# A change to a kernel

A Trainium2 kernel in Tile. Each change is traced through the code before it is run; then its result is given, and at the end why.

## The inputs

From the reference program:

~~~python
D_MODEL = 1024
BATCH = 1
SEQ = 1024
DEPTH = 1
N_META = 16
GRID_W = 64
HEAD_DIM = 128
N_Q_HEADS = 8
N_KV_HEADS = 2
Q_GROUP = N_Q_HEADS // N_KV_HEADS
Q_WIDTH = N_Q_HEADS * HEAD_DIM
KV_WIDTH = N_KV_HEADS * HEAD_DIM
RNN_WIDTH = D_MODEL
RNN_BLOCKS = 8
RNN_BLOCK = RNN_WIDTH // RNN_BLOCKS
CONV_W = 4
CONV_PAD_L = CONV_W // 2
CONV_PAD_R = CONV_W - 1 - CONV_PAD_L
RG_C = 8.0
ROPE_THETA = 10000.0
ROPE_AXIS_DIM = HEAD_DIM // 2
ROPE_PAIRS = ROPE_AXIS_DIM // 2
Q_BLOCK = 128
D_FF = ((8 * D_MODEL + 3 * 256 - 1) // (3 * 256)) * 256
IN_WIDTH = Q_WIDTH + 2 * KV_WIDTH + 2 * RNN_WIDTH + 2 * D_MODEL
EPS = 1e-6
kernel_name = 'hybrid_rglru_axial_gqa_encoder_block'
_drawn_inputs = setup_inputs
def setup_inputs(seed: int = 0) -> dict:
    key = jax.random.key(seed)
    ks = jax.random.split(key, 20)
    f32 = jnp.float32
    def nrm(k, shape, fan_in):
        return jax.random.normal(k, shape, f32) * (fan_in ** -0.5)
    x = jax.random.normal(ks[0], (BATCH, SEQ, D_MODEL), f32)
    meta_tokens = jax.random.normal(ks[1], (N_META, D_MODEL), f32)
    norm1_g = 1.0 + 0.05 * jax.random.normal(ks[2], (DEPTH, D_MODEL), f32)
    w_in = nrm(ks[3], (DEPTH, D_MODEL, IN_WIDTH), D_MODEL)
    conv_w = nrm(ks[4], (DEPTH, CONV_W, RNN_WIDTH), CONV_W)
    conv_b = 0.02 * jax.random.normal(ks[5], (DEPTH, RNN_WIDTH), f32)
    rg_wa = nrm(ks[6], (DEPTH, 2, RNN_BLOCKS, RNN_BLOCK, RNN_BLOCK), RNN_BLOCK)
    rg_ba = 0.02 * jax.random.normal(ks[7], (DEPTH, 2, RNN_WIDTH), f32)
    rg_wx = nrm(ks[8], (DEPTH, 2, RNN_BLOCKS, RNN_BLOCK, RNN_BLOCK), RNN_BLOCK)
    rg_bx = 0.02 * jax.random.normal(ks[9], (DEPTH, 2, RNN_WIDTH), f32)
    a_c = jax.random.uniform(ks[10], (DEPTH, 2, RNN_WIDTH), f32, 0.9, 0.999)
    s = a_c ** (1.0 / RG_C)
    rg_lambda = jnp.log(s) - jnp.log1p(-s)
    q_norm_g = 1.0 + 0.05 * jax.random.normal(ks[11], (DEPTH, HEAD_DIM), f32)
    k_norm_g = 1.0 + 0.05 * jax.random.normal(ks[12], (DEPTH, HEAD_DIM), f32)
    w_out = nrm(ks[13], (DEPTH, D_MODEL, D_MODEL), D_MODEL)
    norm2_g = 1.0 + 0.05 * jax.random.normal(ks[14], (DEPTH, D_MODEL), f32)
    w_ffn_in = nrm(ks[15], (DEPTH, D_MODEL, 2 * D_FF), D_MODEL)
    w_ffn_out = nrm(ks[16], (DEPTH, D_FF, D_MODEL), D_FF)
    return {'x': x, 'meta_tokens': meta_tokens, 'norm1_g': norm1_g, 'w_in': w_in,
            'conv_w': conv_w, 'conv_b': conv_b, 'rg_wa': rg_wa, 'rg_ba': rg_ba,
            'rg_wx': rg_wx, 'rg_bx': rg_bx, 'rg_lambda': rg_lambda,
            'q_norm_g': q_norm_g, 'k_norm_g': k_norm_g, 'w_out': w_out,
            'norm2_g': norm2_g, 'w_ffn_in': w_ffn_in, 'w_ffn_out': w_ffn_out}
def setup_inputs(seed=0):
    import zlib
    import numpy as np
    out = dict(_drawn_inputs(seed))
    spreads = {}
    factors = {'meta_tokens': 2.69, 'rg_ba': 41.979, 'rg_bx': 27.751, 'q_norm_g': 8.0, 'k_norm_g': 8.0}
    for name, (base, spread) in spreads.items():
        noise = np.random.default_rng([zlib.crc32(name.encode()), seed]).standard_normal(out[name].shape)
        drawn = base * np.exp(spread * noise) if base else spread * noise
        out[name] = __import__('jax').numpy.asarray(drawn.astype(out[name].dtype))
    for name, factor in factors.items():
        out[name] = (out[name] * factor).astype(out[name].dtype)
    return out
~~~

## The kernel

This version passes the check below. Parts that the changes do not touch are left out, as marked.

~~~python
import math
from itertools import chain
from contextlib import ExitStack, nullcontext
import concourse.bass as bass
import concourse.tile as tile
from concourse import mybir
from concourse._compat import with_exitstack
F32 = mybir.dt.float32
F32R = mybir.dt.float32r
F16 = mybir.dt.float16
BF16 = mybir.dt.bfloat16
AF = mybir.ActivationFunctionType
ALU = mybir.AluOpType
AX = mybir.AxisListType
ENG = mybir.EngineType
PSUM = bass.MemoryType.PSUM
D = 1024
T = 1024
NM = 16
NK = T + NM
HD = 128
NH = 8
NKV = 2
NB = 8
DFF = 2816
NF = DFF // 128
EPS = 1e-6
C0 = NM + 512
PG = 4 * C0
KC = 348
KLO = T + 128
KPAIR = KLO + T
COL_Q, COL_K, COL_XR, COL_GR, COL_GA, COL_GM = 0, 1024, 1536, 2560, 3584, 4608
N_PAGES = 15
N_T4 = 12
N_T2 = 10
N_EARLY = 4
KEEP = 5
# ... lines 39 to 63 left out
):
    nc = tc.nc
    V, S, G, PE, SP = nc.vector, nc.scalar, nc.gpsimd, nc.tensor, nc.sync
# ... lines 67 to 72 left out
    dram = ctx.enter_context(tc.tile_pool(name="dram", bufs=1, space=bass.MemoryType.DRAM))
    const = ctx.enter_context(tc.tile_pool(name="const", bufs=1))
    pages = ctx.enter_context(tc.tile_pool(name="pages", bufs=N_PAGES))
    small = ctx.enter_context(tc.tile_pool(name="small", bufs=4))
    rawp = ctx.enter_context(tc.tile_pool(name="rawp", bufs=3))
    small.tile([128, 24], F32, bufs=1, name="shift")
    def page(shape, dtype, name):
        return pages.tile(shape, dtype, tag="pg", name=name)
    def raw_tile(shape):
        return rawp.tile(shape, F32, tag="raw", name="raw")
    def f32(ap):
        return ap.bitcast(F32)
    def split(src, hi, lo, eng=None, behind=(None, None)):
        with tc.issue_after(behind[0].ins) if behind[0] else nullcontext():
            S.activation(out=hi, in_=src, func=AF.Copy)
        with tc.issue_after(behind[1].ins) if behind[1] else nullcontext():
            return (eng or V).tensor_tensor(out=lo, in0=src, in1=f32(hi), op=ALU.subtract)
    def mm3(ps, terms):
        n = len(terms)
        for k, (lh, ll, rh, rl) in enumerate(terms):
            PE.matmul(out=ps, lhsT=lh, rhs=rh, start=(k == 0), stop=False)
            PE.matmul(out=ps, lhsT=lh, rhs=rl, start=False, stop=False)
            PE.matmul(out=ps, lhsT=ll, rhs=rh, start=False, stop=(k == n - 1))
    ident = const.tile([128, 128], F32, name="ident")
    SP.dma_start(out=ident, in_=ident_in)
    ones = const.tile([1, 128], F32, name="ones")
    V.memset(ones, 1.0)
    mask = const.tile([1, 3 * KC - NK], F32, name="mask")
    V.memset(mask, -1e30)
    q_d = [dram.tile([HD, T], F32, name=f"q_d{h}") for h in range(NH)]
    rm_d = [dram.tile([128, T], F32, name=f"rm_d{b}") for b in range(NB)]
    mix_d = dram.tile([KEEP, 128, T], F32, name="mix_d")
    eps = const.tile([128, 1], F32, name="eps")
    V.memset(eps, EPS)
    def rstd_steps(sq_sum, n, count, tag, out, scale=1.0):
        k = sq_sum.shape[1]
        v, sd, r, e = (small.tile([128, 4], F32, tag=tag + nm, name=tag + nm)[:n, :k] for nm in ("v", "s", "r", "e"))
        S.activation(out=sd, in_=sq_sum, func=AF.Sqrt, scale=1.0 / count, bias=eps[:n])
        V.tensor_scalar(out=v, in0=sq_sum, scalar1=-0.5 * scale / count, scalar2=-0.5 * scale * EPS, op0=ALU.mult, op1=ALU.add)
        yield
        V.reciprocal(out=r, in_=sd)
# ... lines 114 to 122 left out
    def rstd(*a):
        out = []
        for _ in rstd_steps(*a[:4], out, *a[4:]):
            pass
        return out[0]
    def norm_rows(rows, n, gain, y):
        ss = small.tile([128, 1], F32, name="ss")
        S.activation(out=y, in_=rows, func=AF.Square, accum_out=ss[:n])
        r = rstd(ss[:n], n, D, "n")
        V.scalar_tensor_tensor(out=y, in0=rows, scalar=r, in1=gain[:n], op0=ALU.mult, op1=ALU.mult)
    def real(c):
        return NM if c == 0 else 0
    kv_pool = tc.tile_pool(name="kv", bufs=1)
    kvp = kv_pool.__enter__()
    kT = kvp.tile([128, 2, NKV, NK], F32R, name="kT")
    vt = kvp.tile([128, 9, 2, NKV * HD], F16, name="vt")
    undo = kvp.tile([128, 1], F32, name="undo")
    X = [[[None, None], [None, None]], [[None, None], [None, None]]]
# ... lines 141 to 144 left out
    def xs(hl, kk, c, a, b):
        return X[hl][kk // 4][c][:, kk % 4, a:b]
    psp = tc.tile_pool(name="ps0", bufs=1, space=PSUM)
    ps0 = psp.__enter__()
    def bank0(name):
        tag, bufs = ("bs", 4) if name in ("xT", "gate", "qTps") else ("bk", 4)
        return ps0.tile([128, 512], F32, tag=tag, bufs=bufs, name=name)
    bank0("gate")
    def load_block(col, eng=None, later=None):
        raw = raw_tile([128, 8, 128])
        SP.dma_start(out=raw, in_=w_in[:, col:col + 128].rearrange("(k p) c -> p k c", p=128))
        w = page([128, 2, 8, 128], F32R, "wblk")
        if later is None:
            split(raw, w[:, 0], w[:, 1], eng)
        else:
            later.append(lambda: split(raw, w[:, 0], w[:, 1], eng))
        return w
    def feat_project(ps, w, c, a, b):
        mm3(ps, [(w[:, 0, kk], w[:, 1, kk], xs(0, kk, c, a, b), xs(1, kk, c, a, b)) for kk in range(8)])
    REAL = [(0, NM, C0, 0), (1, 0, 512, 512)]
    ALL = [(0, 0, C0 // 2, 0), (0, C0 // 2, C0, C0 // 2), (1, 0, 512, C0)]
    def project(name, w, chunks):
        for c, a, e, o in chunks:
            ps = bank0(name)
            feat_project(ps[:, 0:e - a], w, c, a, e)
            yield ps[:, 0:e - a], o, e - a
    p1a_pool = tc.tile_pool(name="p1a", bufs=2)
    pa = p1a_pool.__enter__()
    g1b = pa.tile([128, D], F32, bufs=1, name="g1b")
    qgb = pa.tile([128, HD], F32, bufs=1, name="qgb")
    kgb = pa.tile([128, HD], F32, bufs=1, name="kgb")
    rope = page([128, 2, 8, HD], F32, "rope")
    cosT, sinT = rope[:, 0], rope[:, 1]
    vm = pa.tile([128, NKV * HD], F32, bufs=1, name="vm")
    xt = {}
    slots = []
    def load_x(t):
        if not slots:
            p = page([128, 2, D], F32, "xp")
            slots.extend([p[:, 0], p[:, 1]])
        d = slots.pop(0)
        if t == "m":
            xt[t] = d[:NM]
            SP.dma_start(out=xt[t], in_=meta_tokens)
        else:
            xt[t] = d
            SP.dma_start(out=d, in_=x[128 * t:128 * t + 128])
    def load_raw(col, j):
        raw = raw_tile([128, 2, 512])
        SP.dma_start(out=raw, in_=w_in[256 * j:256 * j + 256, col:col + 512].rearrange("(k p) c -> p k c", p=128))
        return raw
    def split_group(raw):
        w = page([128, 2, 2, 512], F32R, "wgrp")
        split(raw, w[:, :, 0], w[:, :, 1])
        return w
    def load_group(col):
        return [split_group(load_raw(col, j)) for j in range(4)]
    def norm1_steps(t, ys):
        ys[t] = y = pa.tile([128, D], F32, name="y")
        rows = xt.pop(t)
        ss = small.tile([128, 1], F32, name="ss")
# ... lines 206 to 212 left out
        V.scalar_tensor_tensor(out=y, in0=rows, scalar=r[0], in1=g1b, op0=ALU.mult, op1=ALU.mult)
        yield
    def norm1_rows(t):
        y = pa.tile([128, D], F32, name="y")
        n = NM if t == "m" else 128
        norm_rows(xt.pop(t), n, g1b, y[:n])
        return t, y
    def norm1_T(t, y):
        for _ in norm1_T_steps(t, y):
            pass
    def norm1_T_steps(t, y):
        n, c, o = (NM, 0, 0) if t == "m" else (128, t // 4, real(t // 4) + 128 * (t % 4))
        src = []
        for kh in range(2):
            ps = bank0("xT")
            for k in range(4):
                PE.transpose(out=ps[:, n * k:n * k + n], in_=y[:n, 512 * kh + 128 * k:512 * kh + 128 * k + 128], identity=ident[:n, :n])
            src.append(ps[:, 0:4 * n].rearrange("p (k t) -> p k t", k=4))
        yield
        for kh in range(2):
            split(src[kh], X[0][kh][c][:, :, o:o + n], X[1][kh][c][:, :, o:o + n])
        yield
    def nat_project(ps, w, c, o, js=range(4)):
        for j in js:
            for k in range(2):
                kk = 2 * j + k
                lh, ll = xs(0, kk, c, o, o + 128), xs(1, kk, c, o, o + 128)
                PE.matmul(out=ps, lhsT=lh, rhs=w[j][:, k, 0], start=(kk == 0), stop=False)
                PE.matmul(out=ps, lhsT=lh, rhs=w[j][:, k, 1], start=False, stop=False)
                PE.matmul(out=ps, lhsT=ll, rhs=w[j][:, k, 0], start=False, stop=(kk == 7))
    def swap_terms(dst, src, sn, nh):
        s4 = src.rearrange("p h (a f i) -> p h a f i", a=2, f=2)
        d4 = dst.rearrange("p h (a f i) -> p h a f i", a=2, f=2)
        n4 = sn.rearrange("p (a f i) -> p a f i", a=2, f=2)
        for f in range(2):
            V.tensor_tensor(
                out=d4[:, :, :, f], in0=s4[:, :, :, 1 - f],
                in1=n4[:, :, f].unsqueeze(1).to_broadcast([128, nh, 2, 32]), op=ALU.mult,
            )
    def head_norm_rope(ps, n, nh, gain, t, scale):
        src = ps.rearrange("p (h d) -> p h d", h=nh)
        sq = pa.tile([128, HD], F32, name="sq")
        ss = small.tile([128, 4], F32, name="hs")
# ... lines 256 to 258 left out
        qn = pa.tile([128, 4, HD], F32, bufs=3, name="qn")
# ... lines 260 to 263 left out
        qs = pa.tile([128, 4, HD], F32, name="qs")
        swap_terms(qs[:, :nh], qn[:, :nh], sinT[:, t], nh)
        V.tensor_tensor(out=qn[:, :nh], in0=qn[:, :nh], in1=cosT[:, t].unsqueeze(1).to_broadcast([128, nh, HD]), op=ALU.mult)
        V.tensor_tensor(out=qn[:, :nh], in0=qn[:, :nh], in1=qs[:, :nh], op=ALU.add)
        return qn
    def emit_kv(t, w, ps=None):
        c, o, n = (0, 0, NM) if t == "m" else (t // 4, real(t // 4) + 128 * (t % 4), 128)
        if ps is None:
            ps = bank0("kvps")
            nat_project(ps, w, c, o)
        if t == "m":
            S.activation(out=vm[:NM], in_=ps[:NM, 256:512], func=AF.Copy)
        else:
            S.activation(out=vf[:, t], in_=ps[:, 256:512], func=AF.Copy)
        return head_norm_rope(ps[:n, 0:256], n, NKV, kgb, t, 1.0)
    def emit_kT(t, kn):
        n, o = (NM, T) if t == "m" else (128, 128 * t)
        ps = bank0("kTps")
        for h in range(NKV):
            PE.transpose(out=ps[:, n * h:n * h + n], in_=kn[:n, h], identity=ident[:n, :n])
        split(ps[:, 0:NKV * n].rearrange("p (h t) -> p h t", h=NKV), kT[:, 0, :, o:o + n], kT[:, 1, :, o:o + n])
    def emit_q(t, w):
        ps = bank0("qps")
        nat_project(ps, w, t // 4, real(t // 4) + 128 * (t % 4))
        return head_norm_rope(ps, 128, 4, qgb, t, HD ** -0.5)
    def emit_qT(t, g, qn):
        ps = bank0("qTps")
        for h in range(4):
            PE.transpose(out=ps[:, 128 * h:128 * h + 128], in_=qn[:, h], identity=ident)
        st = pa.tile([128, 4, 128], F32, name="qst")
        S.activation(out=st, in_=ps.rearrange("p (h t) -> p h t", h=4), func=AF.Copy)
        for h in range(4):
            SP.dma_start(out=q_d[4 * g + h][:, 128 * t:128 * t + 128], in_=st[:, h])
    warm = small.tile([128, 1], F32, bufs=1, name="warm")
# ... lines 298 to 306 left out
    def run(g, n=99):
        for _ in range(n):
            if next(g, g) is g:
                break
    with tc.manual_schedule(engines={ENG.PE, ENG.DVE, ENG.Activation}):
        kvs = [bank0("kvps") for _ in range(2)]
        def kv_part(t, *js):
            nat_project(kvs[t], wkv, 0, NM + 128 * t, js)
# ... lines 315 to 342 left out
    vf = pa.tile([128, 8, NKV * HD], F32, bufs=1, name="vf")
    ready = []
    def flush(lag):
        while len(ready) > lag:
            fn, *a = ready.pop(0)
            fn(*a)
    for t in list(range(8)) + ["m"]:
        if t != "m" and 2 <= t + 2 < 7:
            load_x(t + 3)
# ... lines 352 to 358 left out
    rows = pa.tile([88, 128], F32, bufs=1, name="rows")
# ... lines 360 to 364 left out
    cst = const.tile([128, 88], F32, name="cst")
    cL = const.tile([128, 16], F32, name="cL")
    ncL = const.tile([128, 16], F32, name="ncL")
    def emit_consts():
        ps = bank0("cps")
        PE.transpose(out=ps[:, 0:88], in_=rows, identity=ident[:88, :88])
        V.tensor_copy(out=cst, in_=ps[:, 0:88])
        lam = cst[:, 32:48]
        ng = const.tile([128, 16], F32, name="ng")
        z = const.tile([128, 16], F32, name="z")
        w = const.tile([128, 16], F32, name="lw")
        w2 = const.tile([128, 16], F32, name="lw2")
        acc = const.tile([128, 16], F32, name="lacc")
        V.tensor_scalar(out=ng, in0=lam, scalar1=-1.0, scalar2=None, op0=ALU.mult)
        V.tensor_tensor(out=z, in0=lam, in1=ng, op=ALU.min)
        S.activation(out=z, in_=z, func=AF.Exp)
        V.tensor_scalar(out=w, in0=z, scalar1=2.0, scalar2=None, op0=ALU.add)
        V.reciprocal(out=w, in_=w)
        V.tensor_tensor(out=w, in0=w, in1=z, op=ALU.mult)
        V.tensor_tensor(out=w2, in0=w, in1=w, op=ALU.mult)
        V.tensor_scalar(out=acc, in0=w2, scalar1=1.0 / 17, scalar2=1.0 / 15, op0=ALU.mult, op1=ALU.add)
# ... lines 386 to 388 left out
        V.tensor_tensor(out=acc, in0=acc, in1=w, op=ALU.mult)
        V.tensor_scalar(out=ng, in0=ng, scalar1=0.0, scalar2=None, op0=ALU.max)
        V.scalar_tensor_tensor(out=acc, in0=acc, scalar=2.0, in1=ng, op0=ALU.mult, op1=ALU.add)
        V.tensor_scalar(out=cL, in0=acc, scalar1=8.0, scalar2=None, op0=ALU.mult)
        V.tensor_scalar(out=ncL, in0=acc, scalar1=-8.0, scalar2=None, op0=ALU.mult)
    def emit_v():
        mx = small.tile([128, 2], F32, bufs=1, name="mx")
        V.memset(mx, 0.0)
        V.tensor_reduce(out=mx[:, 0:1], in_=vf, axis=AX.XY, op=ALU.max, apply_absolute_value=True)
        V.tensor_reduce(out=mx[:NM, 1:2], in_=vm[:NM], axis=AX.X, op=ALU.max, apply_absolute_value=True)
        m1 = small.tile([128, 1], F32, bufs=1, name="m1")
        V.tensor_tensor(out=m1, in0=mx[:, 0:1], in1=mx[:, 1:2], op=ALU.max)
        ma = small.tile([128, 1], F32, bufs=1, name="ma")
        G.partition_all_reduce(ma, m1, 128, bass.bass_isa.ReduceOp.absmax)
        V.tensor_scalar(out=ma, in0=ma, scalar1=1e-30, scalar2=None, op0=ALU.max)
        V.tensor_scalar(out=undo, in0=ma, scalar1=2.0 ** -29, scalar2=None, op0=ALU.mult)
        V.tensor_scalar(out=m1, in0=ma, scalar1=2.0 ** -14, scalar2=None, op0=ALU.mult)
        vsc = small.tile([128, 1], F32, bufs=1, name="vsc")
        V.reciprocal(out=vsc, in_=m1)
        V.memset(vt[:, 8], 0.0)
        S.activation(out=vt[:, 0:8, 0], in_=vf, func=AF.Copy, scale=vsc)
        V.scalar_tensor_tensor(out=vt[:, 0:8, 1], in0=vf, scalar=vsc, in1=vt[:, 0:8, 0], op0=ALU.mult, op1=ALU.subtract)
        for p in (0, 32):
            S.activation(out=vt[p:p + NM, 8, 0], in_=vm[:NM], func=AF.Copy, scale=vsc[:NM])
        V.scalar_tensor_tensor(out=vt[64:64 + NM, 8, 0], in0=vm[:NM], scalar=vsc[:NM], in1=vt[:NM, 8, 0], op0=ALU.mult, op1=ALU.subtract)
# ... lines 414 to 423 left out
    def next_block():
        while cols and len(loaded) < 3:
            loaded.append(load_block(cols.pop(0)))
        return loaded.pop(0)
    xr0 = list(project("xr", next_block(), ALL))
    flush(0)
    p1a_pool.__exit__(None, None, None)
    p1b_pool = tc.tile_pool(name="p1b", bufs=1, reuse_waits="tile")
    pb = p1b_pool.__enter__()
    def load_gates(b):
        raw = pb.tile([128, 2, 2, 128], F32, name="graw")
        SP.dma_start(out=raw[:, :, 0], in_=rg_wa[0][:, b].rearrange("r c d -> c r d"))
        SP.dma_start(out=raw[:, :, 1], in_=rg_wx[0][:, b].rearrange("r c d -> c r d"))
        w = pb.tile([128, 2, 2, 2, 128], F32R, name="gw")
        split(raw, w[:, 0], w[:, 1])
        return w
    def xr_project(b, parts):
        xp = pb.tile([128, NK + 3], F32, name="xrp")
# ... lines 442 to 445 left out
        xc = pb.tile([128, NK], F32, bufs=2, name="xc")
# ... lines 447 to 451 left out
        xh = pb.tile([128, 2, NK], F32R, name="xch")
        split(xc, xh[:, 0], xh[:, 1])
        return xc, xh
    def gm_project(b, w):
        sg = pb.tile([128, T], F32, name="sg")
        for ps, o, n in project("gm", w, REAL):
            S.activation(out=sg[:, o:o + n], in_=ps, func=AF.Sigmoid)
        return sg
    def gr_project(b, w, sg, tg):
        for ps, o, n in project("gr", w, REAL):
            t = tg[:, o:o + n]
            S.activation(out=t, in_=ps, func=AF.Square)
            V.tensor_scalar(out=t, in0=t, scalar1=0.044715, scalar2=1.0, op0=ALU.mult, op1=ALU.add)
            V.tensor_tensor(out=t, in0=t, in1=ps, op=ALU.mult)
            S.activation(out=t, in_=t, func=AF.Tanh, scale=math.sqrt(2.0 / math.pi))
            V.scalar_tensor_tensor(out=t, in0=t, scalar=1.0, in1=ps, op0=ALU.add, op1=ALU.mult)
            V.scalar_tensor_tensor(out=t, in0=t, scalar=0.5, in1=sg[:, o:o + n], op0=ALU.mult, op1=ALU.mult)
            yield
# ... lines 470 to 484 left out
    def decays(b, ri, xc):
        aa = page([128, 2, NK], F32, "aa")
        for r in range(2):
# ... lines 488 to 490 left out
            a1, a2 = aa[:, r, lo:NK], pb.tile([128, NK], F32, name="a2")[:, lo:NK]
# ... lines 492 to 511 left out
        V.tensor_tensor(out=hf, in0=hf, in1=hb, op=ALU.add)
        V.tensor_tensor(out=hf, in0=hf, in1=tg, op=ALU.mult)
        SP.dma_start(out=rm_d[b], in_=hf)
    def load_head(h, later=None):
        raw = raw_tile([128, T])
        SP.dma_start(out=raw, in_=q_d[h])
        q = page([128, 2, T], F32R, "qh")
        if later is None:
            split(raw, q[:, 0], q[:, 1], G)
        else:
            later.append(lambda: split(raw, q[:, 0], q[:, 1], G))
        return q
    gw = load_gates(0)
    conv = xr_project(0, xr0)
    for b in range(NB):
        sg = gm_project(b, next_block())
        tg = pb.tile([128, T], F32, name="tg")
        gr = gr_project(b, next_block(), sg, tg)
        next(gr)
        if b + 1 == NB:
            q = load_head(0)
        ri = gates(b, gw, conv[1])
        w = next_block()
        if b + 1 < NB:
            gw = load_gates(b + 1)
        next(gr)
        aa = decays(b, ri, conv[0])
        if b + 1 < NB:
            conv = xr_project(b + 1, project("xr", w, ALL))
        scans(b, ri, aa, tg)
    def gate(dst, ps):
        S.activation(out=dst, in_=ps, func=AF.Tanh, scale=0.5)
        G.tensor_scalar(out=dst, in0=dst, scalar1=1.0, scalar2=undo, op0=ALU.add, op1=ALU.mult)
    ga0 = page([128, 2, T], F32, "gar")
    SP.dma_start(out=ga0[:, 1], in_=rm_d[0])
    w_ga = next_block()
    for ps, o, n in project("ga", w, REAL[:1]):
        gate(ga0[:, 0, o:o + n], ps)
    p1b_pool.__exit__(None, None, None)
    psp.__exit__(None, None, None)
    p2_pool = tc.tile_pool(name="p2", bufs=2, reuse_waits="tile")
    p2 = p2_pool.__enter__()
    psp = tc.tile_pool(name="ps2", bufs=1, space=PSUM, reuse_waits="tile")
    ps2 = psp.__enter__()
    def fill_bank(name):
        return ps2.tile([128, 512], F32, tag="fill", bufs=2, name=name)
    SB = [ps2.tile([128, 3, 512], F32, name=f"S{i}") for i in range(2)]
    PP = [p2.tile([128, KPAIR], F16, bufs=1, name=f"PP{i}") for i in range(4)]
    for p in PP:
        G.memset(p[:, T:KLO], 0.0)
    n_tile = [0]
    copies, maxima = [], []
    PT = {}
    def emit_scores(h, i, q):
        kv = h // 4
        n = n_tile[0]
        n_tile[0] += 1
        s = SB[n % 2]
        pair = PP[n % 4]
        if n < 2:
            PE.matmul(out=s[:, 2, NK - 2 * KC:KC], lhsT=ones, rhs=mask, start=True, stop=True)
        for j in range(3):
            a, e = KC * j, min(KC * j + KC, NK)
            qs = slice(128 * i, 128 * i + 128)
            mm3(s[:, j, 0:e - a], [(q[:, 0, qs], q[:, 1, qs], kT[:, 0, kv, a:e], kT[:, 1, kv, a:e])])
        nm = small.tile([128, 1], F32, name="nm")
        maxima.append(V.tensor_reduce(out=nm, in_=s[:, :, 0:KC], axis=AX.XY, op=ALU.max, negate=True))
        p = p2.tile([128, 3, KC], F32, name="p")
        den = small.tile([128, 1], F32, name="den")
        S.activation(out=p, in_=s[:, :, 0:KC], func=AF.Exp, bias=nm, accum_out=den)
        r = small.tile([128, 1], F32, name="pr")
        V.tensor_scalar(out=den, in0=den, scalar1=2.0 ** -14, scalar2=None, op0=ALU.mult)
        V.reciprocal(out=r, in_=den)
        pf = p.rearrange("p j k -> p (j k)")[:, 0:NK]
        S.activation(out=pair[:, 0:NK], in_=pf, func=AF.Copy, scale=r)
        copies.append(S.activation(out=pair[:, T + 64:T + 64 + NM], in_=pf[:, T:NK], func=AF.Copy, scale=r))
        for a, e, o in ((0, T, KLO), (T, NK, T + 32)):
            V.scalar_tensor_tensor(out=pair[:, o:o + e - a], in0=pf[:, a:e], scalar=r, in1=pair[:, a:e], op0=ALU.mult, op1=ALU.subtract)
        if i % 2 == 0:
            PT[h, i // 2] = p2.tile([128, 17, 256], F16, name="PT")
        SP.dma_start_transpose(
            out=PT[h, i // 2][:, :, 128 * (i % 2):128 * (i % 2) + 128], in_=pair,
        )
    def emit_pv(h, u, gar):
        kv = h // 4
        pt = PT.pop((h, u))
        ps = fill_bank("pv")[:, 0:256]
        vs = slice(HD * kv, HD * kv + HD)
        terms = [(j, 0, j) for j in range(9)] + [(j, 0, 9 + j) for j in range(8)] + [(j, 1, j) for j in range(8)]
        for n, (j, hl, m) in enumerate(terms):
            PE.matmul(out=ps, lhsT=vt[:, j, hl, vs], rhs=pt[:, m], start=(n == 0), stop=(n == len(terms) - 1))
        c = slice(256 * u, 256 * u + 256)
        V.tensor_tensor(out=gar[:, 0, c], in0=gar[:, 0, c], in1=ps, op=ALU.mult)
        G.tensor_tensor(out=gar[:, 1, c], in0=gar[:, 0, c], in1=gar[:, 1, c], op=ALU.add)
        if u % 2 == 0:
            return
        cs = slice(256 * u - 256, 256 * u + 256)
        if h < KEEP:
            SP.dma_start(out=mix_d[h][:, cs], in_=gar[:, 1, cs])
        elif h == NH - 1:
            keep(h, u // 2)
    def load_gar(h):
        g = page([128, 2, T], F32, "gar")
        SP.dma_start(out=g[:, 1], in_=rm_d[h])
        return g
    def ga_steps(w, gar, chunks=range(2)):
        for c in chunks:
            ps = fill_bank("gap")
            a = real(c)
            for k4 in range(4):
                for kk in (2 * k4, 2 * k4 + 1):
                    lh, ll, rh, rl = w[:, 0, kk], w[:, 1, kk], xs(0, kk, c, a, a + 512), xs(1, kk, c, a, a + 512)
                    PE.matmul(out=ps, lhsT=lh, rhs=rh, start=(kk == 0), stop=False)
                    PE.matmul(out=ps, lhsT=lh, rhs=rl, start=False, stop=False)
                    PE.matmul(out=ps, lhsT=ll, rhs=rh, start=False, stop=(kk == 7))
                if k4 == 3:
                    gate(gar[:, 0, 512 * c:512 * c + 512], ps)
                yield
    M, MH = {}, {}
    def behind():
        return copies[-3], maxima[-1]
    def load_mix(c, k):
        if k == 0:
            M[c] = [page([128, 4, 512], F32R, f"M{hl}{c}") for hl in range(2)]
        raw = raw_tile([128, 2, 512])
        SP.dma_start(out=raw, in_=mix_d[k:k + 2, :, 512 * c:512 * c + 512].rearrange("h d t -> d h t"))
        yield
        split(raw, M[c][0][:, k:k + 2], M[c][1][:, k:k + 2], behind=behind())
        yield
    def load_kept(h):
        MH[h] = page([128, 2, T], F32R, "MH")
        raw = raw_tile([128, T])
        SP.dma_start(out=raw, in_=mix_d[h])
        yield
        split(raw, MH[h][:, 0], MH[h][:, 1], behind=behind())
        yield
    def keep(h, c):
        if c == 0:
            MH[h] = page([128, 2, T], F32R, "MH")
        cs = slice(512 * c, 512 * c + 512)
        split(gar[h][:, 1, cs], MH[h][:, 0, cs], MH[h][:, 1, cs], behind=behind() if h < NH - 1 else (None, None))
    wo = {}
    def load_wout(j, n):
        raw = raw_tile([128, 2, 512])
        SP.dma_start(out=raw, in_=w_out[256 * j:256 * j + 256, 512 * n:512 * n + 512].rearrange("(k p) c -> p k c", p=128))
        wo[j, n] = page([128, 2, 2, 512], F32R, "wo")
        yield
        split(raw, wo[j, n][:, :, 0], wo[j, n][:, :, 1], G, behind=(copies[-3], None))
        yield
    hres = {}
    def out_half(t, n, kh, ps):
        c, o = t // 4, 128 * (t % 4)
        for j in range(2):
            w = wo[2 * kh + j, n]
            for k in range(2):
                if kh:
                    lh, ll = (MH[4 + 2 * j + k][:, hl, 512 * c + o:512 * c + o + 128] for hl in range(2))
                else:
                    lh, ll = (M[c][hl][:, 2 * j + k, o:o + 128] for hl in range(2))
                PE.matmul(out=ps, lhsT=lh, rhs=w[:, k, 0], start=(j == 0 and k == 0), stop=False)
                PE.matmul(out=ps, lhsT=lh, rhs=w[:, k, 1], start=False, stop=False)
                PE.matmul(out=ps, lhsT=ll, rhs=w[:, k, 0], start=False, stop=(j == 1 and k == 1))
            if j == 1:
                hs = hres[t][:, 512 * n:512 * n + 512]
                if kh == 0 and t < 4:
                    V.tensor_copy(out=hs, in_=ps)
                else:
                    V.tensor_tensor(out=hs, in0=hs, in1=ps, op=ALU.add)
            yield
    def out_steps():
        for j in range(2):
            p = page([128, 2, D], F32, "h")
            hres[2 * j], hres[2 * j + 1] = p[:, 0], p[:, 1]
        for n in range(2):
            for t in range(4):
                yield from out_half(t, n, 0, fill_bank("oph"))
    pend = []
    gar = {0: ga0, 1: load_gar(1)}
    steps = chain(ga_steps(w, ga0, [1]), ga_steps(w_ga, gar[1]))
    items = {
        "M0": load_mix(0, 0), "M2": load_mix(0, 2), "M4": load_kept(4), "w00": load_wout(0, 0), "w10": load_wout(1, 0),
        "w01": load_wout(0, 1), "w11": load_wout(1, 1), "w20": load_wout(2, 0), "w30": load_wout(3, 0),
        "w21": load_wout(2, 1), "w31": load_wout(3, 1),
    }
    ahead = {
        (6, 1): ["M0", (5, 0)],
        (6, 2): ["M2"],
        (6, 3): ["M0", "w00"],
        (6, 4): ["w10"],
        (6, 5): ["M2", "w00", (5, 1)],
        (6, 6): ["w01"],
        (6, 7): ["w10", "M4"],
        (7, 0): ["w11"],
        (7, 1): ["w01", (6, 0)],
        (7, 3): ["M4", "w11", "w20"],
        (7, 5): [(6, 1)],
        (7, 6): ["w30"],
        (7, 7): ["w20", "w21", "w30", "w31", "w21", "w31"],
    }
    later = {}
    for h in range(NH):
        for i in range(8):
            emit_scores(h, i, q)
            for fn in later.pop((h, i), ()):
                fn()
            if i == (1 if h < NH - 2 else 0) and h + 1 < NH:
                q_n = load_head(h + 1, later.setdefault((h, i + 2), []))
            if i == 2 and h + 2 < NH:
                w_ga = load_block(COL_GA + 128 * (h + 2), G, later.setdefault((h, 4), []))
            if i == 3 and h + 2 < NH:
                gar[h + 2] = load_gar(h + 2)
            for nm in ahead.get((h, i), ()):
                if nm in items:
                    next(items[nm])
                else:
                    keep(*nm)
            if i == 5 and h + 2 < NH:
                steps = ga_steps(w_ga, gar[h + 2])
            if (h, i) == (NH - 1, 0):
                steps = out_steps()
            if i % 2 == 1:
                if len(pend) > 1:
                    u = pend.pop(0)
                    emit_pv(*u, gar[u[0]])
                pend.append((h, i // 2))
            for _ in range(1 if h or i > 4 else 2 if i > 1 else 3):
                next(steps, None)
        q = q_n
    for _ in steps:
        pass
    for k in (0, 2):
        for _ in load_mix(1, k):
            pass
    for k in range(4):
        if k % 2 == 0 and pend:
            u = pend.pop(0)
            emit_pv(*u, gar[u[0]])
        for _ in out_half(k, 0, 1, SB[k % 2][:, k // 2]):
            pass
    p2_pool.__exit__(None, None, None)
    psp.__exit__(None, None, None)
    kv_pool.__exit__(None, None, None)
    p3_pool = tc.tile_pool(name="p3", bufs=1, reuse_waits="tile")
    p3 = p3_pool.__enter__()
    psp = tc.tile_pool(name="ps3", bufs=1, space=PSUM, reuse_waits="tile")
    ps3 = psp.__enter__()
    def bank(name):
        return ps3.tile([128, 512], F32, tag="bk", bufs=8, name=name)
    def t4(shape, dtype, name):
        return p3.tile(shape, dtype, tag="t4", bufs=N_T4, name=name)
    def t2(name):
        return p3.tile([128, 512], F32, tag="t2", bufs=N_T2, name=name)
    g2b = t4([128, D], F32, "g2b")
    SP.dma_start(out=g2b, in_=norm2_g.to_broadcast([128, D]))
    HB = {}
    def hb(name):
        if name not in HB:
            HB[name] = [page([128, 4, 512], F32R, f"{name}{hl}") for hl in range(2)]
        return HB[name]
    h_d = [dram.tile([128, D], F32, name=f"h_d{t}") for t in range(8)]
    def norm2_rows(t):
        y = t4([128, D], F32, "y2")
        norm_rows(hres[t], 128, g2b, y)
        SP.dma_start(out=h_d[t], in_=hres[t])
        return y
    def hn_T(t, y):
        ps = []
        for kh in range(2):
            p = bank("hT")
            for k in range(4):
                kk = 4 * kh + k
                PE.transpose(out=p[:, 128 * k:128 * k + 128], in_=y[:, 128 * kk:128 * kk + 128], identity=ident)
            ps.append(p.rearrange("p (k t) -> p k t", k=4))
        return ps
    def put(nm, t, src):
        o = slice(128 * (t % 4), 128 * (t % 4) + 128)
        hi, lo = hb(nm)
        return split(src, hi[:, :, o], lo[:, :, o])
    def norm2_lower(t, y):
        for nm, p in zip(("B11", "B21"), hn_T(t, y)):
            put(nm, t, p)
    def tmp(name):
        return t2(name).rearrange("p (k t) -> p k t", k=4)
    def wholes(t):
        o = slice(128 * (t % 4), 128 * (t % 4) + 128)
        r = []
        for nm in ("B11", "B21"):
            b = tmp("whole")
            hi, lo = hb(nm)
            G.tensor_tensor(out=b, in0=f32(hi)[:, :, o], in1=f32(lo)[:, :, o], op=ALU.add)
            r.append(b)
        return r
    def norm2_upper(t, y, bb):
        b12, b22 = hn_T(t, y)
        o = slice(128 * (t % 4), 128 * (t % 4) + 128)
        c22, c3 = tmp("c22"), tmp("c3")
        S.activation(out=c22, in_=b22, func=AF.Copy)
        V.tensor_tensor(out=c3, in0=c22, in1=b12, op=ALU.subtract)
        put("T3", t, c3)
        if bb:
            c1, c4 = bb
            V.tensor_tensor(out=c1, in0=b12, in1=c1, op=ALU.subtract)
        else:
            c1 = tmp("c1")
            (h11, l11), (h21, l21) = ([f32(p)[:, :, o] for p in hb(nm)] for nm in ("B11", "B21"))
            V.tensor_tensor(out=c1, in0=b12, in1=h11, op=ALU.subtract)
            V.tensor_tensor(out=c1, in0=c1, in1=l11, op=ALU.subtract)
        V.tensor_tensor(out=c22, in0=c22, in1=c1, op=ALU.subtract)
        urgent.append(put("T2", t, c22))
        put("B22", t, b22)
        if bb:
            V.tensor_tensor(out=c4, in0=c4, in1=c22, op=ALU.subtract)
        yield
        put("T1", t, c1)
        yield
        if not bb:
            c4 = tmp("c4")
            V.tensor_tensor(out=c4, in0=h21, in1=c22, op=ALU.subtract)
            V.tensor_tensor(out=c4, in0=c4, in1=l21, op=ALU.add)
        put("T4", t, c4)
    urgent = []
    def out_tile(t, n, kh):
        for _ in out_half(t, n, kh, bank("ops")):
            pass
    for t in range(4, 8):
        hres[t] = t4([128, D], F32, "h")
        SP.dma_start(out=hres[t], in_=x[128 * t:128 * t + 128])
    ys = {}
    xr = {}
    for t in range(4):
        xr[t] = raw_tile([128, D])
        SP.dma_start(out=xr[t], in_=x[128 * t:128 * t + 128])
        out_tile(t, 1, 1)
        V.tensor_tensor(out=hres[t], in0=hres[t], in1=xr[t], op=ALU.add)
        ys[t] = norm2_rows(t)
    for t in range(4, 8):
        out_tile(t, 0, 0)
    W = {}
    NFP = NF // 2
    act_d = [dram.tile([7, 128, 512], F32, name=f"act_d{j}") for j in range(NFP)]
    wot_d = [dram.tile([4, 128, 512], F32, name=f"wot_d{j}") for j in range(NFP)]
    def wsplit(f, nm, src, eng=None):
        w = t4([128, 2, 512], F32R, "w" + nm)
        split(src, w[:, 0], w[:, 1], eng)
        W[f, nm] = w
    def load_win(col, r=None):
        r = raw_tile([128, 8, 128]) if r is None else r.rearrange("p (k c) -> p k c", k=8)
        SP.dma_start(out=r, in_=w_ffn_in[:, col:col + 128].rearrange("(k p) c -> p k c", p=128))
        r = r.rearrange("p k c -> p (k c)")
        return r[:, 0:512], r[:, 512:1024]
    def prep_early(f, raw=None):
        for nm, a in zip(("A11", "A12"), raw or load_win(128 * f)):
            wsplit(f, nm, a)
    def prep(f):
        r = page([128, 2, D], F32, "wraw") if f % 2 else None
        a11, a12 = load_win(128 * f, r[:, 0] if f % 2 else None)
        if f == 0:
            prep_early(0, (a11, a12))
            yield
        a21, a22 = load_win(DFF + 128 * f, r[:, 1] if f % 2 else None)
        if f >= N_EARLY:
            wsplit(f, "A11", a11)
            yield
            wsplit(f, "A12", a12)
            yield
        s3 = t2("s3")
        V.tensor_tensor(out=s3, in0=a11, in1=a21, op=ALU.subtract)
        wsplit(f, "S3", s3)
        yield
        s1, s2 = t2("s1"), t2("s2")
        V.tensor_tensor(out=s1, in0=a21, in1=a22, op=ALU.add)
        V.tensor_tensor(out=s2, in0=s1, in1=a11, op=ALU.subtract)
        wsplit(f, "S2", s2)
        V.tensor_tensor(out=s2, in0=a12, in1=s2, op=ALU.subtract)
        yield
        wsplit(f, "S1", s1)
        yield
        wsplit(f, "A22", a22)
        yield
        wsplit(f, "S4", s2)
        yield
    def product(f, wn, bn):
        ps = bank(wn + bn)
        w, (bh, bl) = W.pop((f, wn)), hb(bn)
        for k in range(4):
            lh, ll = (w[:, hl, 128 * k:128 * k + 128] for hl in range(2))
            PE.matmul(out=ps, lhsT=lh, rhs=bh[:, k], start=k == 0, stop=False)
            PE.matmul(out=ps, lhsT=lh, rhs=bl[:, k], start=False, stop=False)
            PE.matmul(out=ps, lhsT=ll, rhs=bh[:, k], start=False, stop=k == 3)
        return ps
    def add(o, a, b):
        V.tensor_tensor(out=o, in0=a, in1=b, op=ALU.add)
    act = {}
    stores = []
    p1s = {}
    def early(f):
        ps = product(f, "A11", "B11")
        act[f] = t4([128, 2, 512], F32, "act")
        p1s[f] = act[f][:, 1]
        S.activation(out=p1s[f], in_=ps, func=AF.Copy)
        yield
        ps = product(f, "A12", "B21")
        add(act[f][:, 0], p1s[f], ps)
        S.activation(out=act[f][:, 0], in_=act[f][:, 0], func=AF.Silu)
        yield
    def ffn_in(f):
        if f not in act:
            yield from early(f)
        ps = product(f, "S3", "T3")
        u2 = p1s.pop(f)
        u3 = t2("u3")
        add(u3, u2, ps)
        yield
        ps = product(f, "S2", "T2")
        add(u3, u3, ps)
        add(u2, u2, ps)
        yield
        ps = product(f, "S1", "T1")
        c22 = t2("c22f")
        add(c22, u3, ps)
        add(u2, u2, ps)
        yield
        ps = product(f, "A22", "T4")
        add(u3, u3, ps)
        V.tensor_tensor(out=act[f][:, 0], in0=act[f][:, 0], in1=u3, op=ALU.mult)
        yield
        ps = product(f, "S4", "B22")
        add(u2, u2, ps)
        S.activation(out=u2, in_=u2, func=AF.Silu)
        V.tensor_tensor(out=act[f][:, 1], in0=act[f][:, 1], in1=c22, op=ALU.mult)
        yield
    def flush_stores():
        while stores:
            d, s = stores.pop(0)
            SP.dma_start(out=d, in_=s)
    def act_sums(j):
        p, q = act.pop(2 * j), act.pop(2 * j + 1)
        s = [t2("as") for _ in range(4)]
        G.tensor_tensor(out=s[0], in0=p[:, 1], in1=q[:, 1], op=ALU.add)
        G.tensor_tensor(out=s[1], in0=s[0], in1=p[:, 0], op=ALU.subtract)
        G.tensor_tensor(out=s[2], in0=p[:, 0], in1=p[:, 1], op=ALU.subtract)
        G.tensor_tensor(out=s[3], in0=q[:, 0], in1=s[1], op=ALU.subtract)
        stores.extend((act_d[j][i], a) for i, a in enumerate((p[:, 0], q[:, 0], q[:, 1], *s)))
    def wout_sums(j):
        r = []
        for f in (2 * j, 2 * j + 1):
            w = raw_tile([128, D])
            SP.dma_start(out=w, in_=w_ffn_out[128 * f:128 * f + 128])
            r += [w[:, 0:512], w[:, 512:1024]]
        s = [t2("bs") for _ in range(4)]
        G.tensor_tensor(out=s[0], in0=r[1], in1=r[0], op=ALU.subtract)
        G.tensor_tensor(out=s[1], in0=r[3], in1=s[0], op=ALU.subtract)
        G.tensor_tensor(out=s[2], in0=r[3], in1=r[1], op=ALU.subtract)
        G.tensor_tensor(out=s[3], in0=r[2], in1=s[1], op=ALU.subtract)
        stores.extend((wot_d[j][i], a) for i, a in enumerate(s))
    preps = {}
    def step_prep(f, n=1):
        if f >= NF:
            return
        if f not in preps:
            preps[f] = prep(f)
        for _ in range(n):
            next(preps[f], None)
    ww = {}
    for t in range(4):
        out_tile(4 + t, 1, 0)
        norm2_lower(t, ys.pop(t))
        if t < 3:
            ww[4 + t] = wholes(4 + t)
    upper = {}
    def up(t):
        upper[t] = norm2_upper(t, ys.pop(t), ww.pop(t, None))
        next(upper[t])
    for t in range(4, 8):
        for n in range(2):
            out_tile(t, n, 1)
        ys[t] = norm2_rows(t)
        if t == 4:
            step_prep(0, 3)
        else:
            if t > 5:
                up(t - 2)
            if t < 7:
                prep_early(t - 4)
    def run(g):
        for _ in g:
            pass
    run(early(0))
    up(6)
    run(early(1))
    next(upper[4])
    up(7)
    run(early(2))
    prep_early(3)
    with tc.issue_after(urgent[-1].ins):
        for t in range(5, 8):
            next(upper[t])
        run(early(3))
        for t in range(4, 8):
            run(upper[t])
    step_prep(0, 5)
    wout_at = {f: j for j, f in enumerate((4, 5, 6, 8, 9, 10, 12, 14, 16, 18, 20))}
    for f in range(NF):
        for n, _ in enumerate(ffn_in(f)):
            step_prep(f + 1)
            if n == 3:
                flush_stores()
        step_prep(f + 1, 7)
        if f % 2:
            act_sums(f // 2)
        if f in wout_at:
            wout_sums(wout_at[f])
    flush_stores()
    AS = {"A11": 0, "A12": 1, "A22": 2, "S1": 3, "S2": 4, "S3": 5, "S4": 6}
    BS = {"T1": 0, "T2": 1, "T3": 2, "T4": 3}
    def load_pair(an, bn, j):
        r = t4([128, 2, 512], F32, "pr")
        SP.dma_start(out=r[:, 0], in_=act_d[j][AS[an]])
        if bn in BS:
            src = wot_d[j][BS[bn]]
        else:
            f, n = 2 * j + (bn[1] == "2"), int(bn[2] == "2")
            src = w_ffn_out[128 * f:128 * f + 128, 512 * n:512 * n + 512]
        SP.dma_start(out=r[:, 1], in_=src)
        w = page([128, 2, 2, 512], F32R, "pw")
        split(r, w[:, 0], w[:, 1])
        return w
    seq = [("A11", "B11"), ("S2", "T2"), ("A12", "B21"), ("S3", "T3"), ("S1", "T1"), ("A22", "T4"), ("S4", "B22")]
    chunks = [(i, j) for i in range(7) for j in range(NFP)]
    pairs = {}
    AHEAD = 6
    P1, U2, U3, HX = {}, {}, {}, {}
    def load_hx(q):
        hx = page([128, 4, 512], F32, "hx")
        for t in range(4):
            HX[q, t] = hx[:, t]
            SP.dma_start(out=HX[q, t], in_=h_d[4 * (q // 2) + t][:, 512 * (q % 2):512 * (q % 2) + 512])
    def store_out(q, t, src):
        r = 128 * (4 * (q // 2) + t)
        SP.dma_start(out=out[r:r + 128, 512 * (q % 2):512 * (q % 2) + 512], in_=src)
    for c in chunks[:AHEAD]:
        pairs[c] = load_pair(*seq[c[0]][:2], c[1])
    for n, (i, j) in enumerate(chunks):
        if n + AHEAD < len(chunks):
            c = chunks[n + AHEAD]
            pairs[c] = load_pair(*seq[c[0]][:2], c[1])
        w = pairs.pop((i, j))
        if j == 0:
            banks = [bank("po") for _ in range(4)]
            if i == 0:
                p1 = page([128, 4, 512], F32, "p1o")
            if i == 3:
                u3 = page([128, 4, 512], F32, "u3o")
        for t in range(4):
            lh, ll = (w[:, hl, 0, 128 * t:128 * t + 128] for hl in range(2))
            PE.matmul(out=banks[t], lhsT=lh, rhs=w[:, 0, 1], start=j == 0, stop=False)
            PE.matmul(out=banks[t], lhsT=lh, rhs=w[:, 1, 1], start=False, stop=False)
            PE.matmul(out=banks[t], lhsT=ll, rhs=w[:, 0, 1], start=False, stop=j == NFP - 1)
        q = {2: 0, 4: 3, 5: 2, 6: 1}.get(i)
        if j == 2 and q is not None:
            load_hx(q)
            if i == 5:
                for t in range(4):
                    add(HX[q, t], HX[q, t], u3[:, t])
            if i == 6:
                for t in range(4):
                    add(HX[q, t], HX[q, t], u2[:, t])
        if j == NFP - 1:
            for t in range(4):
                ps = banks[t]
                if i == 0:
                    S.activation(out=p1[:, t], in_=ps, func=AF.Copy)
                elif i == 1:
                    u2 = page([128, 4, 512], F32, "u2o") if t == 0 else u2
                    add(u2[:, t], p1[:, t], ps)
                elif i == 2:
                    add(HX[q, t], HX[q, t], p1[:, t])
                    add(HX[q, t], HX[q, t], ps)
                elif i == 3:
                    add(u3[:, t], u2[:, t], ps)
                elif i == 4:
                    add(HX[q, t], HX[q, t], u3[:, t])
                    add(HX[q, t], HX[q, t], ps)
                    add(u2[:, t], u2[:, t], ps)
                else:
                    add(HX[q, t], HX[q, t], ps)
                if q is not None:
                    store_out(q, t, HX[q, t])
    p3_pool.__exit__(None, None, None)
    psp.__exit__(None, None, None)
_INS = [
# ... lines 1103 to 1105 left out
_OUTS = [((1, 1024, 1024), "float32")]
# ... lines 1107 to 1120 left out
def kernel(**inputs):
# ... lines 1122 to 1128 left out
    for name, a in [(n, inputs[n]) for n in _INS] + list(_constants().items()):
        a = _np.ascontiguousarray(a)
        arrays[f"in_{name}_dram"] = a
        args.append(nc.dram_tensor(f"in_{name}_dram", a.shape, _mybir.dt.from_np(a.dtype), kind="ExternalInput").ap())
    for i, (shape, dtype) in enumerate(_OUTS):
        dt = _mybir.dt.from_np(_np.dtype(dtype))
        args.append(nc.dram_tensor(f"out_{i}_dram", shape, dt, kind="ExternalOutput").ap())
    with _tile.TileContext(nc) as tc:
        tile_hybrid_encoder_block(tc, *args)
    r = _run(nc, [arrays], core_ids=[0])
    got = tuple(r.results[0][f"out_{i}_dram"] for i in range(len(_OUTS)))
    return got[0]
~~~

## The check

Each version is built for the chip and then run in the instruction-level simulator with its race detector on. The run must end, and the outputs must be finite and agree with the reference within bounds. A version can fail by a data race, a semaphore race, a deadlock, NaN or inf, wrong values, a read of memory that it has not written, or a refusal by the build. The simulator fills memory that was never written with NaN and refuses most reads of bytes that still belong to an earlier tile. Tile gives a tile its slot at its first write; tiles of one tag take their slots in the order in which the code first writes them, while other ready work may be reordered; a deadlock over slots is found when the kernel is built.

## Change 1, to the kernel above

~~~diff
--- before.py
+++ after.py
@@ -629,34 +629,33 @@
                 yield
     M, MH = {}, {}
     def behind():
-        return copies[-3], maxima[-1]
+        return (copies[-3], maxima[-1]) if len(maxima) < 8 * NH else (None, None)
     def load_mix(c, k):
         if k == 0:
             M[c] = [page([128, 4, 512], F32R, f"M{hl}{c}") for hl in range(2)]
         raw = raw_tile([128, 2, 512])
         SP.dma_start(out=raw, in_=mix_d[k:k + 2, :, 512 * c:512 * c + 512].rearrange("h d t -> d h t"))
         yield
-        split(raw, M[c][0][:, k:k + 2], M[c][1][:, k:k + 2], behind=behind())
-        yield
+        yield split(raw, M[c][0][:, k:k + 2], M[c][1][:, k:k + 2], behind=behind())
     def load_kept(h):
         MH[h] = page([128, 2, T], F32R, "MH")
         raw = raw_tile([128, T])
         SP.dma_start(out=raw, in_=mix_d[h])
         yield
-        split(raw, MH[h][:, 0], MH[h][:, 1], behind=behind())
+        split(raw, MH[h][:, 0], MH[h][:, 1])
         yield
     def keep(h, c):
         if c == 0:
             MH[h] = page([128, 2, T], F32R, "MH")
         cs = slice(512 * c, 512 * c + 512)
-        split(gar[h][:, 1, cs], MH[h][:, 0, cs], MH[h][:, 1, cs], behind=behind() if h < NH - 1 else (None, None))
+        split(gar[h][:, 1, cs], MH[h][:, 0, cs], MH[h][:, 1, cs], behind=behind())
     wo = {}
     def load_wout(j, n):
         raw = raw_tile([128, 2, 512])
         SP.dma_start(out=raw, in_=w_out[256 * j:256 * j + 256, 512 * n:512 * n + 512].rearrange("(k p) c -> p k c", p=128))
         wo[j, n] = page([128, 2, 2, 512], F32R, "wo")
         yield
-        split(raw, wo[j, n][:, :, 0], wo[j, n][:, :, 1], G, behind=(copies[-3], None))
+        split(raw, wo[j, n][:, :, 0], wo[j, n][:, :, 1], behind=behind())
         yield
     hres = {}
     def out_half(t, n, kh, ps):
@@ -695,19 +694,17 @@
     }
     ahead = {
         (6, 1): ["M0", (5, 0)],
-        (6, 2): ["M2"],
-        (6, 3): ["M0", "w00"],
-        (6, 4): ["w10"],
-        (6, 5): ["M2", "w00", (5, 1)],
-        (6, 6): ["w01"],
-        (6, 7): ["w10", "M4"],
-        (7, 0): ["w11"],
-        (7, 1): ["w01", (6, 0)],
-        (7, 3): ["M4", "w11", "w20"],
-        (7, 5): [(6, 1)],
+        (6, 3): ["M0", "M2"],
+        (6, 5): ["M2", "w00"],
+        (6, 6): ["w10"],
+        (6, 7): ["w00", "w01"],
+        (7, 1): ["w10", "w11"],
+        (7, 3): ["w01", "M4"],
+        (7, 5): ["w11", "w20"],
         (7, 6): ["w30"],
-        (7, 7): ["w20", "w21", "w30", "w31", "w21", "w31"],
+        (7, 7): ["M4", (5, 1), "w20", (6, 0), "w30", "w21", (6, 1), "w31", "w21", "w31"],
     }
+    rest = {(5, 6), (6, 0), (6, 2), (7, 0)}
     later = {}
     for h in range(NH):
         for i in range(8):
@@ -727,21 +724,19 @@
                     keep(*nm)
             if i == 5 and h + 2 < NH:
                 steps = ga_steps(w_ga, gar[h + 2])
-            if (h, i) == (NH - 1, 0):
+            if (h, i) == (NH - 1, 1):
                 steps = out_steps()
             if i % 2 == 1:
                 if len(pend) > 1:
                     u = pend.pop(0)
                     emit_pv(*u, gar[u[0]])
                 pend.append((h, i // 2))
-            for _ in range(1 if h or i > 4 else 2 if i > 1 else 3):
+            for _ in range(0 if (h, i) in rest else 1 if h or i > 4 else 2 if i > 1 else 3):
                 next(steps, None)
         q = q_n
     for _ in steps:
         pass
-    for k in (0, 2):
-        for _ in load_mix(1, k):
-            pass
+    M1 = list(chain(load_mix(1, 0), load_mix(1, 2)))[-1]
     for k in range(4):
         if k % 2 == 0 and pend:
             u = pend.pop(0)
@@ -842,7 +837,8 @@
         xr[t] = raw_tile([128, D])
         SP.dma_start(out=xr[t], in_=x[128 * t:128 * t + 128])
         out_tile(t, 1, 1)
-        V.tensor_tensor(out=hres[t], in0=hres[t], in1=xr[t], op=ALU.add)
+        with tc.issue_after(M1.ins) if t == 0 else nullcontext():
+            V.tensor_tensor(out=hres[t], in0=hres[t], in1=xr[t], op=ALU.add)
         ys[t] = norm2_rows(t)
     for t in range(4, 8):
         out_tile(t, 0, 0)
~~~

### Trace

**Step 1. The diff, in order.**
- `behind()` returns `(None, None)` once `len(maxima)` is 64.
- `load_mix` yields the result of its second `split`. Its buffers stay: tag "raw" (3 slots) and two "pg" pages `M{hl}{c}`.
- `load_kept` loses its issue edge. `keep` uses `behind()` for every head.
- `load_wout` moves its low part from gpsimd to vector and adds edges.
- `ahead` is reordered and `rest` skips four `next(steps)`.
- `out_steps()` starts at (7,1) instead of (7,0).
- `M1` names the last value of `chain(load_mix(1, 0), load_mix(1, 2))`.
- The add into `hres[0]` is issued after `M1.ins`.

**Step 2. `behind()`.** `emit_scores` appends one entry to `maxima` per call and runs before `ahead`. At (7,6) the length is 63, at (7,7) it is 64. Every edge therefore goes from an earlier ACT copy or an earlier vector reduce to a later split. `copies[-3]` exists from (6,1) on. At (7,7) and after there are no edges. These edges cannot close a cycle by themselves.

**Step 3. Generator counts.** Each item has two yields, and `ahead` names each twice: M0 (6,1),(6,3); M2 (6,3),(6,5); w00 (6,5),(6,7); w10 (6,6),(7,1); w01 (6,7),(7,3); w11 (7,1),(7,5); M4 (7,3),(7,7); w20 (7,5),(7,7); w30 (7,6),(7,7); w21 and w31 twice at (7,7). No `StopIteration`, and every `split` is emitted.

**Step 4. Do the skips leave `gar[7]` ungated?** `ga_steps(w_ga, gar[7])` has 8 yields. It advances at (5,5), (5,7), (6,1), (6,3), (6,4), (6,5), (6,6), (6,7): exactly 8. The first user, `emit_pv(7,0)`, is popped at (7,5). Nothing is lost.

**Step 5. Do `keep` and `out_half` read written bytes?** `emit_pv(5,1)` is popped at (5,7), before `keep(5,0)` at (6,1). `emit_pv(5,3)` comes at (6,3), `(6,1)` at (6,7) and `(6,3)` at (7,3), all before the keeps at (7,7). `out_half(0,0,0)` reads `wo[0,0]` at (7,1), split at (6,7), and `wo[1,0]` at (7,2), split at (7,1). `M[0]` is complete at (6,5). n=1 runs after the loop, with w01 split at (7,3) and w11 at (7,5). The reads are covered.

**Step 6. The vector low part of `load_wout`.** Raw and page are both SBUF, fp32 in and F32R out, the same form as the other splits. It is legal.

**Step 7. Tag "raw".** Order: head 7 (6,0), M0 (6,1), M2 (6,3), w00 (6,5), w10 (6,6), w01 (6,7), w11 (7,1), M4 (7,3), w20 (7,5), w30 (7,6), w21, w31. The most that are open is three, for example M4, w20, w30 after (7,6). Each fourth write follows an earlier split, so no wait points forward.

**Step 8. Tag "pg", 15 slots, heads 6 and 7.** Lines 141 to 144, which fill `X`, are left out, so the count with X pages is not formed. The later count needs none of them, since X was last read at (6,7). At (7,7), after the scores finish with the last q, the live pages are gar5, gar6, gar7, MH5, M00, M10, w00, w10, w01, w11 and two "h" pages: 12. MH4 makes 13; `keep(5,1)` ends gar5; w20, MH6, w30 make 15; `keep(6,1)` ends gar6; w21 makes 15; w31 is a sixteenth.

**Step 9. Who frees a page for w31?** A first guess is w00 after its use for t=3. That is wrong: `out_tile(t, 0, 0)` for t in 4..7 reads `wo[0,0]` and `wo[1,0]` again, and `out_tile(4 + t, 1, 0)` reads `wo[0,1]` and `wo[1,1]`. All eight wo pages live into the last phase. The two M[0] pages do end with `out_steps`. Its matmuls need w01, w11 and fill banks, none of which depends on w31. So w31 and MH7 take those two slots. Does the same hold for the next pages?

**Step 10. The pages of `load_mix(1, 0)`.** Then alive: MH4 to MH7 (4), wo (8), "h" (2), gar7 (1) = 15. gar7 ends with `keep(7,1)`, which runs through `emit_pv(7,3)` and writes the existing MH7. One slot is freed: `M[1][0]` (high) takes it. `M[1][1]` (low), written by the vector subtraction, is the sixteenth page and needs one more slot. Candidates:
- MH and wo pages: their last readers are `out_tile(t, n, 1)` for t 4..7. The banks of tag "bk" are first written in code order, and the banks of `out_tile(4..7, 0, 0)` stand before them. Those matmuls read `M[1][hl]`. So they cannot end first.
- "h" page 0 (`hres[0]`, `hres[1]`): ends after `norm2_rows(1)` and its store.
- "h" page 1 (`hres[2]`, `hres[3]`): ends after `norm2_rows(3)`.

Before the change page 0 could be freed. The two raw tiles of `load_mix(1, ...)` hold two raw slots, and `xr[0]` takes the third. The add into `hres[0]` frees it, `xr[1]` takes it, `hres[1]` finishes, page 0 is released, and the low part is written. That explains how 16 pages fit in 15 slots, by reordering ready work.

**Step 11. The new edge.** `yield split(...)` returns the vector `tensor_tensor`, so `M1` is the low subtraction for k=2, writing `M[1][1][:, 2:4]`. `M[1][1]` must have its slot by then, and its first write is the k=0 subtraction. Now `with tc.issue_after(M1.ins) if t == 0` holds `V.tensor_tensor(out=hres[t], in0=hres[t], in1=xr[t], ...)` behind it, on the same engine. The chain: add into `hres[0]` waits for M1; M1 waits for the `M[1][1]` slot; that slot waits for "h" page 0, which waits for `norm2_rows(0)`, which reads the sum from the add. It is a closed cycle.

**Step 12. Can page 1 escape it?** `hres[2]` needs `xr[2]`, the third raw tile after `xr[0]`. Raw slots: both `load_mix(1)` tiles are held until their low subtractions, and `xr[0]` is held until the blocked add. `xr[1]` and `xr[2]` get no slot. Page 1 is not freed. Every other page is first written after `M[1][1]`, and the MH, wo and gar pages are accounted for. No route remains.

**Step 13. Forecast.** The reads, generators and operands close. The fault that is certain on every order is the slot cycle between the sixteenth page and the add issued after `M1.ins`. It is met at the build, before any value is computed. No other fault is ahead of it, so the forecast is a deadlock over slots of tag "pg".

Verdict before the run: it deadlocks (chance of passing: 5 in 100).

### Result

The version deadlocked.

~~~text
DeadlockException: Deadlock detected!
Tile raw_7579 (needed by I-7580, InstDMACopy from kernel.py::838) is waiting for a slot of tag 'raw' (without tag= or offset=, a tile's tag is its name) of pool 'rawp' (bufs=3); all of that tag's slots are held by raw_7403, raw_7407, raw_7548.
Tile M11_7402 (needed by I-7406, InstTensorTensor from kernel.py::89) is waiting for a slot of tag 'pg' of pool 'pages' (bufs=15); all of that tag's slots are held by M01_7401, MH_6641, MH_7092, MH_7283, MH_7328, h_7029, h_7030, wo_6821, wo_6881, wo_6914, wo_7000, wo_7186, wo_7247, wo_7290, wo_7295.
If the tiles on a line above must be live at the same time, raise bufs= for their tag or give some of them another tag.
  line 1132, in kernel: with _tile.TileContext(nc) as tc:
~~~

## Trying a fix

Steps 10 to 12 found this cycle: `M11_7402` needs `h` page 0, held until `norm2_rows(1)`, while the add into `hres[0]`, holding `raw_7548`, sits behind `M1`. The edge must start past page 0's last user, at the add into `hres[2]`, the earliest legal place.

~~~diff
--- before.py
+++ after.py
@@ -838,5 +838,5 @@
         SP.dma_start(out=xr[t], in_=x[128 * t:128 * t + 128])
         out_tile(t, 1, 1)
-        with tc.issue_after(M1.ins) if t == 0 else nullcontext():
+        with tc.issue_after(M1.ins) if t == 2 else nullcontext():
             V.tensor_tensor(out=hres[t], in0=hres[t], in1=xr[t], op=ALU.add)
         ys[t] = norm2_rows(t)
~~~

The adds into `hres[0]` and `hres[1]` run with `xr[0]` and `xr[1]` in the third raw slot in turn, their stores and norms end page 0, and `M[1][1]` takes it. `M1` can then issue, and `xr[2]` has the slot that `xr[1]` left. No tile or byte is added. The later `B11` and `B21` pages could still hide a slot fault, but their demand is that of the passing kernel, so this weighs little. Chance of passing: 86 in 100.

The patched version passed the check.

The run confirms that the later edge breaks the slot cycle and that nothing hidden behind it fails the check; the patched version was not run on a chip. The patch cures the fault for the check. It gives up part of the change: the add into `hres[0]` no longer waits for `M1`. "the earliest legal place" holds among adds of `xr[t]`; the add in `out_half` for row 2 comes earlier. `t == 3` would likely serve too, but was not run.

## Why change 1 failed

The deciding rule is that an ordering edge must not hold back the instructions that release the slot which the edge's source waits for. That a slot is given at first write comes from the check's description; that it is held until the tile's last access is inferred, and the list of holders agrees with it. Before the change the page demand was the same, but nothing held back the adds into `hres[0]` and `hres[1]`, so the first "h" page could be released.

On a chip. The build stops while the instructions are being ordered, so no program exists and nothing reaches a chip.

The trace in hindsight. The forecast was right, and by the real cause. Steps 10 to 12 decided it, and the message bears out the third raw slot that step 12 predicted. Recounted against the code, step 10 is false in one sentence: `out_tile(t, n, 1)` is the last reader of the MH pages and of `wo[2, n]` and `wo[3, n]` only. The last readers of `wo[0, n]` and `wo[1, n]` are the `kh` 0 products of rows 4 to 7, as step 9 says; those read `M[1]` themselves, so the conclusion stands. Step 1 also speaks of a second `split` in `load_mix`, which has one; it is the second yield that carries the result. Step 12 calls `xr[2]` the third raw tile after `xr[0]`; it is the second, after `xr[1]`. Its "Every other page" also passes over `M[1][0]`, which is written before `M[1][1]` and appears in the message as `M01_7401`; the products that read it read `M[1][1]` too, so it cannot end first. The w00 guess in step 9 was corrected there. Step 8 left the X pages uncounted because lines 141 to 144 are left out; the holder list contains none. The schedule in `ahead` and `rest`, cleared in steps 3 to 5, is untouched in the patched version and passed with it.

To carry over. When an ordering edge is added from an instruction that must wait, itself or through an earlier one, for a slot of a full tag, list the holders of every slot and check that at least one can be released without the instruction placed behind the edge. Count the load buffers held on the same path too.
